# A change to a kernel

A Trainium2 kernel in Tile. Each change is traced through the code before it is run; then its result is given, and at the end why.

## The inputs

From the reference program:

~~~python
D_MODEL = 2048
BATCH = 1
SEQ = 256
DEPTH = 1
MIX_WIDTH = D_MODEL
DIFF_WIDTH = MIX_WIDTH // 2
MLA_WIDTH = MIX_WIDTH - DIFF_WIDTH
DH_DIFF = 64
DV_DIFF = 2 * DH_DIFF
H_DIFF = DIFF_WIDTH // DV_DIFF
QK_NOPE = 128
QK_ROPE = 64
QK_HEAD = QK_NOPE + QK_ROPE
V_MLA = 128
H_MLA = MLA_WIDTH // V_MLA
Q_LORA = 512
KV_LORA = 256
ROPE_THETA = 10000.0
D_FF = ((8 * D_MODEL + 3 * 256 - 1) // (3 * 256)) * 256
REL_BUCKETS = 32
REL_MAX_DIST = 128
Q_BLOCK = 128
EPS = 1e-6
Q_DIFF_COLS = H_DIFF * 2 * DH_DIFF
K_DIFF_COLS = H_DIFF * 2 * DH_DIFF
V_DIFF_COLS = H_DIFF * DV_DIFF
IN_COLS = Q_DIFF_COLS + K_DIFF_COLS + V_DIFF_COLS + Q_LORA + KV_LORA + QK_ROPE
CONV_WIDTH = D_MODEL // 2
CONV_K = 3
HEAD_DIM = 128
ATTN_WIDTH = D_MODEL // 2
N_HEADS = ATTN_WIDTH // HEAD_DIM
D_FF_2 = 4 * D_MODEL
BLOCK_Q = 128
SPLIT_SIZES = (CONV_WIDTH, CONV_WIDTH, CONV_WIDTH,
               ATTN_WIDTH, ATTN_WIDTH, ATTN_WIDTH,
               N_HEADS, D_MODEL, D_MODEL)
def setup_inputs(seed=0):
    out = dict(first_inputs(seed))
    for name, value in second_inputs(seed + 1).items():
        if name != "x":
            out[name + "_2"] = value
    return out
def setup_inputs(seed=0):
    import zlib
    import numpy as np
    out = dict(_drawn_inputs(seed))
    spreads = {}
    factors = {'g_norm1': 8.0,
     'g_q_diff': 8.0,
     'g_k_diff': 8.0,
     'lambda_vecs': 8.0,
     'g_subln': 8.0,
     'g_q_a': 8.0,
     'g_kv_a': 8.0,
     'g_q_mla': 8.0,
     'g_k_mla': 8.0,
     'g_norm2': 6.931,
     'g_mix_2': 3.077,
     'b_gate_2': 8.0,
     'g_mlp_2': 15.387,
     'g_final_2': 7.314,
     'b_f_2': 4.275}
    for name, (base, spread) in spreads.items():
        noise = np.random.default_rng([zlib.crc32(name.encode()), seed]).standard_normal(out[name].shape)
        drawn = base * np.exp(spread * noise) if base else spread * noise
        out[name] = __import__('jax').numpy.asarray(drawn.astype(out[name].dtype))
    for name, factor in factors.items():
        out[name] = (out[name] * factor).astype(out[name].dtype)
    return out
~~~

## The kernel

This version passes the check below. Parts that the changes do not touch are left out, as marked.

~~~python
import math
from collections import deque
from contextlib import ExitStack
import numpy as np
import concourse.bass as bass
import concourse.tile as tile
from concourse import mybir
F32 = mybir.dt.float32
F32R = mybir.dt.float32r
AF = mybir.ActivationFunctionType
ALU = mybir.AluOpType
AX = mybir.AxisListType
P = 128
S = 256
D = 2048
EPS = 1e-6
H = 8
LAMBDA_INIT = 0.8 - 0.6 * math.exp(-0.3 * 0)
# ... lines 19 to 28 stand in the diff
    cst[:, C_ID:C_ID + P] = np.eye(P)
    cst[:, C_TRI:C_TRI + P] = i[:, None] <= i[None, :]
    cst[:, C_ONE:C_ONE + P] = 1.0
    cst[:, C_CAUS:C_CAUS + P] = np.where(i[None, :] <= i[:, None], 0.0, -1e30)
    pos = np.arange(S, dtype=np.float32)
    inv = (np.float32(1.0) / np.float32(10000.0) ** (np.arange(0, 64, 2, dtype=np.float32) / np.float32(64)))
    ang = (pos[:, None] * inv.astype(np.float32)[None, :]).astype(np.float32)
# ... lines 36 to 46 left out
    return {"cst": cst, "hot": hot, "flip": flip}
class Buffers:
    def __init__(self, pool, shape, n, name, dtype=F32):
        self.pool, self.shape, self.name, self.dtype = pool, shape, name, dtype
        self.q, self.at, self.low, self.count, self.closing = deque(range(n)), {}, n, 0, None
    def get(self, dtype=None):
        assert self.q, f"out of {self.name}"
        i = self.q.popleft()
        self.low = min(self.low, len(self.q))
        self.count += 1
        if not isinstance(i, int):
            self.at[id(i)] = i, i
            return i
        t = self.pool.tile(self.shape, dtype or self.dtype, name=f"{self.name}{i}_{self.count}", tag=f"{self.name}{i}")
        self.at[id(t)] = i, t
        return t
    def put(self, t):
        i = self.at.pop(id(t))[0]
        if self.closing and not isinstance(i, int):
            self.check()
        else:
            self.q.append(i)
    def lend(self, views):
        self.q.extend(views)
    def retire(self, then):
        self.q = deque(i for i in self.q if isinstance(i, int))
        self.closing = then
        self.check()
    def check(self):
        if self.closing and all(isinstance(i, int) for i, _ in self.at.values()):
            self.closing()
            self.closing = None
class Banks:
    def __init__(self, banks, name):
        self.q, self.name, self.low = deque(banks), name, len(banks)
    def get(self):
        assert self.q, f"out of {self.name}"
        v = self.q.popleft()
        self.low = min(self.low, len(self.q))
        return v
    def put(self, v):
        self.q.append(v)
class Task:
# ... lines 90 to 97 left out
    def drain(self):
        while not self.done:
            self.step()
class Chunk:
    def __init__(self, w, row, nkt, col, n, lhs, done, need=None, after=None):
        self.w, self.row, self.nkt, self.col, self.n = w, row, nkt, col, n
# ... lines 104 to 110 stand in the diff
        m = per(i)
        out += o[:m]
        o = o[m:]
        out.append(w)
    return out + o
class Kernel:
    def __init__(self, tc, I, out, ctx):
        self.tc, self.nc, self.I, self.out = tc, tc.nc, I, out
        pool = ctx.enter_context(tc.tile_pool(name="sb", bufs=1))
        psum = ctx.enter_context(tc.tile_pool(name="ps", bufs=1, space=bass.MemoryType.PSUM))
        dram = ctx.enter_context(tc.tile_pool(name="dr", bufs=1, space=bass.MemoryType.DRAM))
        self.pool, self.dram = pool, dram
# ... lines 123 to 129 stand in the diff
        self.tp = Banks(banks[4:6], "transpose banks")
        self.att = Banks(banks[6:8], "attention banks")
        self.cst = pool.tile([P, N_CST], F32, name="cst")
        self.ident = self.cst[:, C_ID:C_ID + P]
        self.ones = self.cst[:, C_ONE:C_ONE + P]
# ... lines 135 to 142 stand in the diff
        return self.pool.tile([P, n], F32, name=name or f"sm{self.small_n}")
    def task(self, gen):
        t = Task(gen)
        self.side.append(t)
        return t
    def tick(self):
        for t in list(self.side):
            t.step()
        self.side = [t for t in self.side if not t.done]
    def drain(self, *tasks):
        for t in tasks:
            t.drain()
    def mm(self, out, lhsT, rhs, start=True, stop=True):
        self.nc.tensor.matmul(out, lhsT, rhs, start=start, stop=stop)
    def tr(self, out, in_):
        n = in_.shape[0]
        self.nc.tensor.transpose(out, in_, self.cst[:n, C_ID:C_ID + n])
    def rsqrt(self, out, ss, n, scale=None):
        nc = self.nc
        w = out.shape[-1]
        k = 1.0 if scale is None else 1.0 / scale ** 2
        nc.vector.tensor_scalar(out, ss, k / n, k * EPS, op0=ALU.mult, op1=ALU.add)
        nc.gpsimd.tensor_tensor(out, out, self.mhalf[:, :w], op=ALU.pow)
    @staticmethod
    def actv(slot):
        return slot.rearrange("p (h k t) -> p h k t", h=2, k=4)
# ... lines 169 to 337 stand in the diff
        nc = self.nc
        if sec in (2, 5):
            bb = self.nats.get()
            self.row_bcast(bb, self.I["b_ada"], sec * D + k0 * P, 512)
        yield
        ps = self.att.get()
        if sec in (2, 5):
            self.mm(ps, self.ones, acc)
            nc.vector.tensor_tensor(self.gt(k0 // 4), ps, bb, op=ALU.add)
            self.nats.put(bb)
        else:
            for j in range(nkt):
                self.mm(ps[:, j:j + 1], acc[:, j * P:(j + 1) * P], self.ones[:, 0:1])
            b = self.colB[:, 16 * sec + k0:16 * sec + k0 + nkt]
            dst = self.mod[:, sec, k0:k0 + nkt]
            nc.vector.tensor_tensor(dst, ps[:, :nkt], b, op=ALU.add)
            if sec in (1, 4):
                gr = R_G1 if sec == 1 else R_G2
                nc.vector.scalar_tensor_tensor(dst, dst, 1.0, self.colA[:, gr + k0:gr + k0 + nkt],
# ... lines 357 to 362 stand in the diff
        nc = self.nc
        v = self.actv(slot)
        if scale is None:
            a, b = kts[0], kts[-1] + 1
            src = ps[:, :(b - a) * P].rearrange("p (k t) -> p k t", t=P)
            nc.scalar.copy(v[:, 0, a:b], src)
            nc.vector.tensor_tensor(v[:, 1, a:b], src, v[:, 0, a:b].bitcast(F32), op=ALU.subtract)
            return
        for i, kt in enumerate(kts):
            src = ps[:, i * P:(i + 1) * P]
            nc.scalar.activation(v[:, 0, kt], src, AF.Copy, scale=scale(kt))
            nc.vector.scalar_tensor_tensor(v[:, 1, kt], src, scale(kt), v[:, 0, kt].bitcast(F32),
                                           op0=ALU.mult, op1=ALU.subtract)
    def tr4(self, nat):
        ps = self.tp.get()
        for j in range(4):
            self.tr(ps[:, j * P:(j + 1) * P], nat[:, j * P:(j + 1) * P])
        return ps
    def nat_to_T(self, nat, slot, delay=1):
        for _ in range(delay):
            yield
        ps = self.tr4(nat)
        self.put_T(slot, ps)
        self.tp.put(ps)
    def sq_sum(self, src, out):
        j = self.nats.get()
        self.nc.scalar.activation(j[:, :src.shape[-1]], src, AF.Square, accum_out=out)
        self.nats.put(j)
    def norm(self, t, hT, gain=None, mod=None, prep=None):
        nc = self.nc
        ss, r = self.nss[:, t:t + 1], self.nr[:, t:t + 1]
        nc.vector.tensor_reduce(ss, self.ssp[:, t, :], axis=AX.X, op=ALU.add)
        self.rsqrt(r, ss, D)
        yield
        pend = []
        for c in range(5):
            if c < 4:
                xn = self.nats.get()
                xs = self.x[:, t, c * 512:(c + 1) * 512]
                if gain is not None:
# ... lines 403 to 405 left out
                pend.append(xn)
            if c > 0:
# ... lines 408 to 410 left out
                if mod is None:
                    self.put_T(slot, ps)
                else:
                    a, sh = mod
                    for j in range(4):
                        kt = 4 * (c - 1) + j
                        src, dst = ps[:, j * P:(j + 1) * P], xn[:, j * P:(j + 1) * P]
                        if j % 2:
                            nc.scalar.activation(dst, src, AF.Identity, scale=a[:, kt:kt + 1], bias=sh[:, kt:kt + 1])
                        else:
                            nc.vector.tensor_scalar(dst, src, a[:, kt:kt + 1], sh[:, kt:kt + 1], op0=ALU.mult, op1=ALU.add)
                    self.put_T(slot, xn)
                self.tp.put(ps)
                self.nats.put(xn)
            yield
    def start(self):
# ... lines 427 to 458 stand in the diff
        self.nss, self.nr = self.small(2, "nss"), self.small(2, "nr")
# ... lines 460 to 488 stand in the diff
            for c in range(4):
# ... lines 490 to 495 stand in the diff
            for t in range(2):
                xn = self.nats.get()
                nc.scalar.activation(xn, self.x[:, t, c * 512:(c + 1) * 512], AF.Copy, scale=self.nr[:, t:t + 1])
                ps = self.tr4(xn)
                nc.vector.tensor_copy(dst[:, :, t], ps.rearrange("p (k s) -> p k s", s=P))
                self.tp.put(ps)
                self.nats.put(xn)
            yield
    def tables(self):
        nc, I = self.nc, self.I
        hot, rel, flip = self.nats.get(), self.small(H, "rel"), self.nats.get()
        nc.gpsimd.dma_start(hot[:32, :], I["hot"])
        nc.gpsimd.dma_start(rel[:32], I["rel_bias"])
        nc.gpsimd.dma_start(flip[:, :256], I["flip"])
        gtail, lvs = flip[:, 256:384], self.nats.get()
        nc.gpsimd.dma_start(gtail[:, 0:64], I["g_q_mla"][0:1, P:192].broadcast_to([P, 64]))
# ... lines 512 to 519 stand in the diff
        self.att.put(ps)
        vec = self.dram.tile([H, 512], F32, name="vec")
        nc.gpsimd.dma_start(vec, hot[:H, :])
        self.nats.put(hot)
# ... lines 524 to 527 left out
        e2 = self.small(2, "e2")
        nc.vector.tensor_reduce(e2, pr.rearrange("p (a b) -> p a b", b=64), axis=AX.X, op=ALU.add)
        nc.scalar.activation(e2, e2, AF.Exp)
        nc.vector.scalar_tensor_tensor(self.lam, e2[:, 0:1], LAMBDA_INIT, e2[:, 1:2], op0=ALU.add, op1=ALU.subtract)
        self.nats.put(lvs)
        yield
        for t in range(2):
            cos, sin = flip[:, P + t * 64:P + t * 64 + 32], flip[:, P + t * 64 + 32:P + t * 64 + 64]
            for a in range(2):
                g1, g2 = gtail[:, a * 64:a * 64 + 32], gtail[:, a * 64 + 32:a * 64 + 64]
                nc.gpsimd.tensor_tensor(self.cg[:, a, t, 0:32], g1, cos, op=ALU.mult)
                nc.gpsimd.tensor_tensor(self.cg[:, a, t, 32:64], g2, cos, op=ALU.mult)
                nc.vector.scalar_tensor_tensor(self.sg[:, a, t, 0:32], g2, -1.0, sin, op0=ALU.mult, op1=ALU.mult)
                nc.gpsimd.tensor_tensor(self.sg[:, a, t, 32:64], g1, sin, op=ALU.mult)
        self.t5 = [self.slots.get() for _ in range(4)]
        hk = {}
        for h in range(H + 2):
# ... lines 545 to 547 left out
            if h > 1:
                g = h - 2
                ps = self.att.get()
                self.mm(ps[:, :384], flip[:, :P], hk[g][:, :384])
                nc.scalar.copy(self.t5[g // 2][:, (g % 2) * 384:(g % 2) * 384 + 384], ps[:, :384])
                self.att.put(ps)
                self.nats.put(hk[g])
            yield
        self.nats.put(flip)
    def t5_bias(self, h, t):
        o = (h % 2) * 384 + (P if t == 0 else 0)
# ... lines 559 to 565 stand in the diff
            self.h1[g] = [self.slots.get(F32R), self.slots.get(F32R)]
        for a in range(o, o + nkt, 2):
            h32 = self.nats.get()
            hv = h32.rearrange("p (k t s) -> p k t s", k=2, t=2)
            for j in range(2):
                kt = 4 * g + a + j
                nc.vector.tensor_scalar(h32[:, j * S:(j + 1) * S], src[:, a + j], self.mod[:, 1, kt:kt + 1],
                                        self.mod[:, 0, kt:kt + 1], op0=ALU.mult, op1=ALU.add)
            for t in range(2):
                v = self.actv(self.h1[g][t])
                nc.scalar.copy(v[:, 0, a:a + 2], hv[:, :, t])
                nc.vector.tensor_tensor(v[:, 1, a:a + 2], hv[:, :, t], v[:, 0, a:a + 2].bitcast(F32), op=ALU.subtract)
            self.nats.put(h32)
        if o + nkt == 4:
            self.slots.put(self.xnT[g])
    def phase_b(self):
        nc = self.nc
# ... lines 583 to 595 stand in the diff
                dst = self.proj[name][:, t * 512:t * 512 + n]
                if k0 == 0:
                    nc.scalar.copy(dst, ps)
                else:
                    nc.vector.tensor_tensor(dst, ps, dst, op=ALU.add)
                if k0 + nkt == 16:
                    self.proj_done(name, t)
            def after():
                if name == order[-1] and (k0 + nkt) % 4 == 0:
                    for s in self.h1[k0 // 4]:
                        self.slots.put(s)
            def lhs(t, kt):
# ... lines 608 to 614 stand in the diff
        elif t == 1 and name[0] in "qk":
            self.qk_tasks[name] = self.task(self.qk_norm(name))
        elif t == 1:
            self.v_done.add(name)
    def latent(self, name, t):
        nc = self.nc
        n, g, nk = (512, R_GQA, 4) if name == "cq" else (256, R_GKVA, 2)
        src = self.proj[name][:, t * 512:t * 512 + n]
        ss = self.lat[:, (0 if name == "cq" else 2) + t:(0 if name == "cq" else 2) + t + 1]
        self.sq_sum(src, ss)
        self.rsqrt(ss, ss, n)
        if name == "ckv":
            pe = self.proj[name][:, t * 512 + 256:t * 512 + 320]
# ... lines 628 to 632 left out
            nc.gpsimd.tensor_tensor(kp, kp, tmp[:, 0:64], op=ALU.add)
            self.nats.put(tmp)
        yield
        xn = self.nats.get()
        nc.scalar.activation(xn[:, :n], src, AF.Copy, scale=ss)
        yield
        ps = self.tp.get()
        for j in range(nk):
            self.tr(ps[:, j * P:(j + 1) * P], xn[:, j * P:(j + 1) * P])
        if name == "cq":
            slot = self.cqT[t] = self.slots.get(F32R)
            self.put_T(slot, ps, lambda kt: self.colA[:, g + kt:g + kt + 1])
        else:
            if t == 0:
                self.ckvT = self.slots.get(F32R)
            self.put_T(self.ckvT, ps, lambda kt: self.colA[:, g + kt % 2:g + kt % 2 + 1], kts=range(2 * t, 2 * t + 2))
        self.tp.put(ps)
        self.nats.put(xn)
        if t == 1:
            self.slots.put(self.proj[name])
    def qk_norm(self, name):
# ... lines 654 to 656 left out
        for t in range(2):
            src = self.proj[name][:, t * 512:(t + 1) * 512]
            sq = self.nats.get()
            nc.gpsimd.tensor_tensor(sq, src, src, op=ALU.mult)
            nc.vector.tensor_reduce(ss[:, t * 8:t * 8 + 8], sq.rearrange("p (a b) -> p a b", b=64), axis=AX.X, op=ALU.add)
            self.nats.put(sq)
        self.rsqrt(ss, ss, 64, scale=0.125 if name[0] == "q" else None)
        yield
        yield
        if name[0] == "k":
            for t in range(2):
                src = self.proj[name][:, t * 512:(t + 1) * 512].rearrange("p (a b) -> p a b", b=64)
                nc.vector.tensor_tensor(src, src, ss[:, t * 8:t * 8 + 8].unsqueeze(2).broadcast_to([P, 8, 64]), op=ALU.mult)
    def pipe(self, items, every=1):
# ... lines 671 to 685 left out
        ps = self.tp.get()
        for i, src in enumerate(pairs):
# ... lines 688 to 690 left out
        ps = self.tp.get()
# ... lines 692 to 696 left out
        ps = self.att.get()
# ... lines 698 to 701 left out
        ps = self.tp.get()
# ... lines 703 to 867 left out
    def phase_c(self):
        nc, I = self.nc, self.I
# ... lines 870 to 887 left out
        def need(t):
            self.drain(*self.latent_tasks)
# ... lines 890 to 909 left out
        c1 = []
        for pr in range(4):
            c1 += mk_q(pr).raws() + mk_kv(pr).raws()
        def mk_o(half, n):
            src = [self.aT, self.bT][half]
            def lhs(t, kt):
                v = self.actv(src[t, kt // 4])
                return v[:, 0, kt % 4], v[:, 1, kt % 4]
# ... lines 918 to 923 left out
            def need(t):
                if half:
                    self.drain(self.attention)
# ... lines 927 to 929 left out
        c2 = [r for n in range(4) for r in mk_o(0, n).raws()]
        c3 = [r for n in range(4) for r in mk_o(1, n).raws()]
# ... lines 932 to 944 left out
    def run_attention(self):
        items = [(h, t) for h in range(H) for t in range(2)]
# ... lines 947 to 954 left out
        return self.task(self.pipe([(d, range(9), d_ready, it) for it in items]
                                   + [(m, range(6), m_ready, it) for it in items]))
    def hT_lhs(self, hT):
        def lhs(t, kt):
            v = self.actv(hT[t, kt // 4])
            return v[:, 0, kt % 4], v[:, 1, kt % 4]
# ... lines 961 to 964 left out
    def ffn(self, hT, need, up, ups, d_ff, w_down, gate, last_after):
# ... lines 966 to 975 left out
        def downs(cs, last):
            def lhs(t, kt):
                v = self.actv(uT[t, cs[0] + kt // 4])
                return v[:, 0, kt % 4], v[:, 1, kt % 4]
            def need_u(t):
                self.drain(*[self.utask[t, c] for c in cs])
# ... lines 982 to 996 left out
        items = []
# ... lines 998 to 1003 left out
    def ffn1(self, hT, need):
        nc, I = self.nc, self.I
        lhs = self.hT_lhs(hT)
# ... lines 1007 to 1024 left out
    def ffn2(self, hT, need):
        nc, I = self.nc, self.I
        lhs = self.hT_lhs(hT)
# ... lines 1028 to 1038 left out
    def mixer(self, hT, need):
        nc, I = self.nc, self.I
        W = I["w_in_2"]
        lhs = self.hT_lhs(hT)
# ... lines 1043 to 1047 left out
        items = []
        def qk_chunk(i):
            nm = ("q", "k")[i // 2] + str(i % 2)
# ... lines 1051 to 1055 left out
        def v_chunk(i):
            def done(t, ps):
                a = i * 344
                while a < (i + 1) * 344:
                    b = min((i + 1) * 344, (a // 512 + 1) * 512)
                    src = ps[:, a - i * 344:b - i * 344]
                    if a < 1024:
                        nm = f"v{a // 512}"
# ... lines 1064 to 1079 left out
        for j in range(2):
# ... lines 1081 to 1094 left out
            def cb_after(st=st, j=j):
                st["task"].drain()
# ... lines 1097 to 1110 left out
        for n in range(4):
# ... lines 1112 to 1137 left out
            def co_need(t):
                self.drain(*self.conv_tasks)
# ... lines 1140 to 1149 left out
            def ao_need(t):
                self.fox.drain()
# ... lines 1152 to 1163 left out
        def m_lhs(t, kt):
            if kt % 4 == 0:
                self.mT_tasks[t, kt // 4].drain()
# ... lines 1167 to 1222 left out
        ps = self.att.get()
# ... lines 1224 to 1231 left out
    def fox_stages(self):
# ... lines 1233 to 1238 left out
        def s0(it, st):
# ... lines 1240 to 1251 left out
            nc.vector.tensor_scalar(dd[:, P:S], ps[:, :P], -1.0, self.cnat[:, 1, h:h + 1], op0=ALU.mult, op1=ALU.add)
            for t in range(2):
                nc.vector.scalar_tensor_tensor(dd[:, 2 * t * P:2 * t * P + P], caus, self.cnat[:, t, h:h + 1],
                                               ps[:, t * P:t * P + P], op0=ALU.add, op1=ALU.subtract)
            self.att.put(ps)
            self.dqk[h] = (qk, dd)
        def s1(it, st):
# ... lines 1259 to 1261 left out
            ps = self.att.get()
            self.mm(ps[:, :n], qk[:, t * P:(t + 1) * P], qk[:, S:S + n])
            L = dd[:, 0:P] if t == 0 else dd[:, P:P + S]
            nc.vector.scalar_tensor_tensor(L, ps[:, :n], P ** -0.5, L, op0=ALU.mult, op1=ALU.add)
            self.att.put(ps)
# ... lines 1267 to 1277 left out
        def s4(it, st):
# ... lines 1279 to 1282 left out
            self.att.put(ps)
            if t and h % 4 == 3:
                for nm in "qkv":
                    self.slots.put(qkv[f"{nm}{h // 4}"])
# ... lines 1287 to 1292 left out
    def final_norm(self, t, gains):
        nc = self.nc
        ss, r = self.nss[:, t:t + 1], self.nr[:, t:t + 1]
        nc.vector.tensor_reduce(ss, self.ssp[:, t, :], axis=AX.X, op=ALU.add)
# ... lines 1297 to 1301 left out
        yield
    def load_gain(self, name):
        s = [self.slots.get(), self.slots.get()]
        src = self.I[name]
        for i in range(2):
            self.row_bcast(s[i], src, i * 1024, 1024)
# ... lines 1308 to 1319 stand in the diff
        c1, c2, c3 = self.phase_c()
# ... lines 1321 to 1329 stand in the diff
            norms[2, t].drain()
        def need3(t):
            norms[3, t].drain()
        def need4(t):
# ... lines 1334 to 1340 stand in the diff
            self.add(its)
        self.pos = 0
        self.pump()
        self.run(b_items[0])
        self.run(b_items[1])
        self.t5_task = self.task(self.tables())
        for its in b_items[2:-1]:
            self.run(its)
# ... lines 1349 to 1360 stand in the diff
        self.free_gt()
# ... lines 1362 to 1386 stand in the diff
    def on_last(self, items, f):
        ch = [it for it in items if it[0] == "w"][-1][1]
        old = ch.done
        def done(t, ps):
            old(t, ps)
            f(t)
        ch.done = done
# ... lines 1394 to 1401 left out
_INS = ["x", "c", "rel_bias", "w_ada", "b_ada", "g_norm1", "w_in", "g_q_diff", "g_k_diff", "lambda_vecs", "g_subln",
        "g_q_a", "w_q_b", "g_kv_a", "w_kv_b", "g_q_mla", "g_k_mla", "w_out", "g_norm2", "w_gate", "w_up", "w_down",
        "g_mix_2", "w_in_2", "b_f_2", "b_gate_2", "conv_w_2", "w_conv_out_2", "w_attn_out_2", "w_mix_out_2",
        "g_mlp_2", "w_ff1_2", "w_ff2_2", "g_final_2"]
def kernel(**inputs):
# ... lines 1407 to 1415 left out
    for name, a in data.items():
        if name in _LAYERED:
            a = a.reshape(a.shape[1:])
        elif a.ndim == 1:
            a = a.reshape(1, -1)
        arrays[f"in_{name}_dram"] = a
        args[name] = nc.dram_tensor(f"in_{name}_dram", a.shape, _mybir.dt.from_np(a.dtype), kind="ExternalInput").ap()
    out = nc.dram_tensor("out_0_dram", (1, S, D), F32, kind="ExternalOutput").ap()
# ... lines 1424 to 1427 left out
~~~

## The check

Each version is built for the chip and then run in the instruction-level simulator with its race detector on. The run must end, and the outputs must be finite and agree with the reference within bounds. A version can fail by a data race, a semaphore race, a deadlock, NaN or inf, wrong values, a read of memory that it has not written, or a refusal by the build. The simulator fills memory that was never written with NaN and refuses most reads of bytes that still belong to an earlier tile. Tile gives a tile its slot at its first write; tiles of one tag take their slots in the order in which the code first writes them, while other ready work may be reordered; a deadlock over slots is found when the kernel is built.

## Change 1, to the kernel above

~~~diff
--- before.py
+++ after.py
@@ -19,10 +19,11 @@
 D_FF = 5632
 D_FF2 = 8192
 C_ID, C_TRI, C_ONE, C_CAUS, N_CST = 0, 128, 256, 384, 512
-R_C, R_G1, R_G2, R_GQA, R_GKVA, R_CONV, R_GQD, R_GKD, R_GSUB, R_GQM, R_GKM, N_ROWS = (
-    0, 16, 32, 48, 52, 54, 78, 79, 80, 81, 82, 83)
+R_G2, R_GQA, R_GKVA, R_CONV, R_GQD, R_GKD, R_GSUB, R_GQM, R_GKM, N_ROWS = (
+    0, 16, 20, 22, 46, 47, 48, 49, 50, 51)
+R_G1 = 64
 KG = [(0, 2), (2, 2), (4, 4), (8, 4), (12, 4)]
-N_SLOT, N_NAT, N_RING = 20, 7, 11
+N_SLOT, N_NAT, N_RAW, N_UNIT = 20, 7, 8, 7
 def shape_constants():
     cst = np.zeros((P, N_CST), np.float32)
     i = np.arange(P)
@@ -104,7 +105,7 @@
         self.lhs, self.done, self.need, self.after = lhs, done, need, after
         self.ps = [None, None]
     def raws(self):
-        return [("w", self, k, min(4, self.nkt - k)) for k in range(0, self.nkt, 4)]
+        return [("w", self, k) for k in range(0, self.nkt, 2)]
 def weave(ws, others, per):
     out, o = [], list(others)
     for i, w in enumerate(ws):
@@ -123,7 +124,8 @@
         self.x = pool.tile([P, 2, D], F32, name="x_res")
         self.slots = Buffers(pool, [P, 1024], N_SLOT, "slot")
         self.nats = Buffers(pool, [P, 512], N_NAT, "nat")
-        self.ring = Buffers(pool, [P, 2048], N_RING, "ring")
+        self.rawb = Buffers(pool, [P, 1024], N_RAW, "raw")
+        self.unitb = Buffers(pool, [P, 2048], N_UNIT, "unit", F32R)
         banks = [psum.tile([P, 512], F32, name=f"bank{i}") for i in range(8)]
         self.acc = Banks(banks[:3], "acc")
         self.adab = Banks(banks[3:4], "ada bank")
@@ -135,8 +137,8 @@
         self.tri = self.cst[:, C_TRI:C_TRI + P]
         self.side = []
         self.items, self.passed = [], deque()
-        self.n_dma = self.n_split = self.raws_live = self.units_live = 0
-        self.R, self.NB, self.early = 6, 4, False
+        self.n_dma = self.n_split = self.units_live = self.n_units = self.n_done = 0
+        self.NB, self.lead = 4, 1
         self.small_n = 0
     def small(self, n, name=None):
         self.small_n += 1
@@ -169,169 +171,129 @@
     def row_bcast(self, dst, ap2d, col, n):
         self.nc.gpsimd.dma_start(dst, ap2d[0:1, col:col + n].broadcast_to([P, n]))
     def add(self, items):
-        for it in items:
-            idx = len(self.items)
-            d = {"kind": it[0], "it": it, "buf": None, "units": [], "split": 0}
-            self.items.append(d)
-            if it[0] == "w":
-                _, ch, k, nk = it
-                for o in range(0, nk, 2):
-                    u = {"item": d, "off": o, "nk": min(2, nk - o), "ch": ch, "kt": k + o, "buf": None}
-                    d["units"].append(u)
-        return items
+        self.items += [{"it": it, "kind": it[0], "raw": None, "buf": None} for it in items]
     def pump(self):
         nc = self.nc
         while True:
             moved = False
-            while self.raws_live < self.R and self.n_dma < len(self.items) and self.ring.q:
+            while self.n_dma < len(self.items) and self.rawb.q:
                 d = self.items[self.n_dma]
-                d["buf"] = self.ring.get()
-                raw = d["buf"]
+                d["rawb"] = self.rawb.get()
                 if d["kind"] == "w":
-                    _, ch, k, nk = d["it"]
-                    w, row, col, n = ch.w, ch.row + k * P, ch.col, ch.n
+                    _, ch, k = d["it"]
+                    w, row, col, n, nk = ch.w, ch.row + k * P, ch.col, ch.n, 2
                 else:
                     _, sec, k0, nkt, r = d["it"]
-                    n = nkt * P
-                    nk = 2048 // n
+                    n, nk = nkt * P, 8 // nkt
                     w, row, col = self.I["w_ada"], r * nk * P, sec * D + k0 * P
-                d["raw"] = raw[:, :nk * n].rearrange("p (k n) -> p k n", n=n)
+                d["raw"] = d["rawb"][:, :nk * n].rearrange("p (k n) -> p k n", n=n)
                 nc.sync.dma_start(d["raw"], w[row:row + nk * P, col:col + n].rearrange("(k p) n -> p k n", p=P))
                 self.n_dma += 1
-                self.raws_live += 1
                 moved = True
-            while self.n_split < len(self.items):
+            while self.n_split < self.n_dma:
                 d = self.items[self.n_split]
-                if d["buf"] is None:
+                if d["kind"] == "a":
+                    self.passed.append((self.n_units, d))
+                elif self.units_live >= self.NB or not self.unitb.q:
                     break
-                if d["kind"] == "a":
-                    self.passed.append(d)
-                    if self.early:
-                        self.use_passed()
-                    self.n_split += 1
-                    moved = True
-                    continue
-                if self.units_live >= self.NB or not self.ring.q:
-                    break
-                u = d["units"][d["split"]]
-                d["split"] += 1
-                n, nk = u["ch"].n, u["nk"]
-                u["buf"] = self.ring.get(F32R)
-                v = u["buf"][:, :2 * nk * n].rearrange("p (h k n) -> p h k n", h=2, n=n)
-                u["v"] = v
-                src = d["raw"][:, u["off"]:u["off"] + nk]
-                nc.scalar.copy(v[:, 0], src)
-                nc.vector.tensor_tensor(v[:, 1], src, v[:, 0].bitcast(F32), op=ALU.subtract)
-                self.units_live += 1
-                if u is d["units"][-1]:
-                    self.n_split += 1
-                    self.ring.put(d["buf"])
-                    self.raws_live -= 1
+                else:
+                    n = d["it"][1].n
+                    d["buf"] = self.unitb.get()
+                    v = d["v"] = d["buf"][:, :4 * n].rearrange("p (h k n) -> p h k n", h=2, n=n)
+                    nc.scalar.copy(v[:, 0], d["raw"])
+                    nc.vector.tensor_tensor(v[:, 1], d["raw"], v[:, 0].bitcast(F32), op=ALU.subtract)
+                    self.units_live += 1
+                    self.n_units += 1
+                    self.rawb.put(d["rawb"])
+                self.n_split += 1
                 moved = True
             if not moved:
                 return
     def use_passed(self):
-        while self.passed:
-            self.ada_item(self.passed.popleft())
-    def unit_mm(self, u, t):
-        ch = u["ch"]
-        if u["kt"] == 0:
+        while self.passed and self.passed[0][0] <= self.n_done + self.lead:
+            self.ada_item(self.passed.popleft()[1])
+    def unit_mm(self, d, t):
+        _, ch, k = d["it"]
+        if k == 0:
             if ch.need:
                 ch.need(t)
             ch.ps[t] = self.acc.get()
         ps = ch.ps[t][:, :ch.n]
-        v = u["v"]
-        for i in range(u["nk"]):
-            kt = u["kt"] + i
-            hi, lo = ch.lhs(t, kt)
-            self.mm(ps, hi, v[:, 0, i], start=kt == 0, stop=False)
+        v = d["v"]
+        for i in range(2):
+            hi, lo = ch.lhs(t, k + i)
+            self.mm(ps, hi, v[:, 0, i], start=k + i == 0, stop=False)
             self.mm(ps, hi, v[:, 1, i], start=False, stop=False)
-            self.mm(ps, lo, v[:, 0, i], start=False, stop=kt == ch.nkt - 1)
-        if u["kt"] + u["nk"] == ch.nkt:
+            self.mm(ps, lo, v[:, 0, i], start=False, stop=k + i == ch.nkt - 1)
+        if k + 2 == ch.nkt:
             ch.done(t, ps)
             self.acc.put(ch.ps[t])
             if t == 1 and ch.after:
                 ch.after()
+        if t == 1:
+            self.unitb.put(d["buf"])
+            self.units_live -= 1
+            self.n_done += 1
+    def between(self):
+        self.pump()
+        self.use_passed()
+        self.pump()
+        self.tick()
     def run(self, items, head=0, tail=0):
-        steps = []
-        first = None
-        for it in items:
-            d = self.items[self.pos]
-            assert d["it"] is it
-            self.pos += 1
-            if d["kind"] == "a":
-                steps.append(("a", d))
-            else:
-                steps += [("u", u) for u in d["units"]]
-        n = len(steps)
-        blocks = []
-        i = 0
+        steps = self.items[self.pos:self.pos + len(items)]
+        assert all(d["it"] is it for d, it in zip(steps, items))
+        self.pos += len(items)
+        i, n = 0, len(steps)
         while i < n:
-            if i < head:
-                j = min(head, n)
-            elif i >= n - tail:
-                j = n
-            else:
-                j = i + 1
-            blocks.append(steps[i:j])
-            i = j
-        for b in blocks:
+            j = min(head, n) if i < head else n if i >= n - tail else i + 1
+            us = [d for d in steps[i:j] if d["kind"] == "w"]
             self.pump()
-            us = [s for s in b if s[0] == "u"]
             if len(us) > 1:
                 for t in range(2):
-                    for _, u in us:
-                        assert u["buf"] is not None
-                        self.unit_mm(u, t)
-                        if t == 1:
-                            self.release(u)
-                        self.pump()
-                        self.tick()
+                    for d in us:
+                        self.unit_mm(d, t)
+                        self.between()
             else:
-                for _, u in us:
-                    self.unit_mm(u, 0)
-                    self.unit_mm(u, 1)
-                    self.release(u)
-                    self.pump()
-                    self.tick()
-            for k, d in b:
-                if k == "a":
-                    while d in self.passed:
-                        self.ada_item(self.passed.popleft())
-                    self.pump()
-                    self.tick()
-    def release(self, u):
-        self.ring.put(u["buf"])
-        self.units_live -= 1
+                for d in us:
+                    self.unit_mm(d, 0)
+                    self.unit_mm(d, 1)
+                self.between()
+            i = j
+        self.use_passed()
     def ada_item(self, d):
         _, sec, k0, nkt, r = d["it"]
         nc = self.nc
-        raw, n = d["raw"], nkt * P
-        nk = 2048 // n
+        n, nk = nkt * P, 8 // nkt
+        kts = [(r * nk + j, d["raw"][:, j]) for j in range(nk)]
         last = (r + 1) * nk == 16
         if sec == 5:
             if r == 0:
                 self.gacc = self.nats.get()
             acc = self.gacc
-            for j in range(nk):
-                c = self.cpad[:, nk * r + j, 0:1]
-                if r == 0 and j == 0:
-                    nc.vector.tensor_scalar(acc, raw[:, j], c, None, op0=ALU.mult)
+            for kt, w in kts:
+                c = self.cpad[:, kt, 0:1]
+                if kt == 0:
+                    nc.vector.tensor_scalar(acc, w, c, None, op0=ALU.mult)
                 else:
-                    nc.vector.scalar_tensor_tensor(acc, raw[:, j], c, acc, op0=ALU.mult, op1=ALU.add)
+                    nc.vector.scalar_tensor_tensor(acc, w, c, acc, op0=ALU.mult, op1=ALU.add)
+            self.rawb.put(d["rawb"])
         else:
-            if r == 0:
+            self.ada_wait.append(d)
+            self.ada_kts += kts
+            if len(self.ada_kts) < 4:
+                return
+            if self.ada_kts[0][0] == 0:
                 self.aps = self.adab.get()
-            for j in range(nk):
-                kt = nk * r + j
-                q = 32 * (j % 4)
-                self.mm(self.aps[q:q + 32, :n], self.cpad[:, kt, :], raw[:, j], start=kt < 4, stop=kt >= 12)
+            for kt, w in self.ada_kts:
+                q = 32 * (kt % 4)
+                self.mm(self.aps[q:q + 32, :n], self.cpad[:, kt, :], w, start=kt < 4, stop=kt >= 12)
+            for e in self.ada_wait:
+                self.rawb.put(e["rawb"])
+            self.ada_wait, self.ada_kts = [], []
             if last:
                 acc = self.nats.get()
                 nc.scalar.copy(acc[:, :n], self.aps[:, :n])
                 self.adab.put(self.aps)
-        self.ring.put(d["buf"])
-        self.raws_live -= 1
         if last:
             self.ada_tasks[sec, k0] = self.task(self.ada_end(sec, k0, nkt, acc))
     def ada_end(self, sec, k0, nkt, acc):
@@ -357,6 +319,8 @@
                                                op0=ALU.add, op1=ALU.mult)
         self.att.put(ps)
         self.nats.put(acc)
+        if sec == 0:
+            self.make_h(k0, nkt)
     def gt(self, n):
         return self.gts[n // 2][:, (n % 2) * 512:(n % 2) * 512 + 512]
     def put_T(self, slot, ps, scale=None, kts=range(4), joint=True):
@@ -427,32 +391,36 @@
         nc, I = self.nc, self.I
         self.mhalf = self.small(32, "mhalf")
         self.cpad = self.pool.tile([P, 16, 32], F32, name="cpad")
-        rowA, rowB = self.nats.get(), self.nats.get()
-        nc.scalar.dma_start(rowA[0:16, :P], I["c"].rearrange("o (r p) -> (o r) p", p=P))
+        rowB = self.nats.get()
+        def rows(dma, t, r, name):
+            src = I[name]
+            while len(src.shape) > 2:
+                src = src.rearrange("a b c -> (a b) c")
+            src = src.rearrange("o (r p) -> (o r) p", p=P)
+            dma(t[r:r + src.shape[0], :P], src)
+        rows(nc.scalar.dma_start, rowB, 0, "c")
         nc.sync.dma_start(self.cst, I["cst"])
         for t in range(2):
             nc.sync.dma_start(self.x[:, t], I["x"][0, t * P:(t + 1) * P, :])
         nc.vector.memset(self.cpad, 0.0)
         nc.vector.memset(self.mhalf, -0.5)
-        def rows(r, name):
-            src = I[name]
-            while len(src.shape) > 2:
-                src = src.rearrange("a b c -> (a b) c")
-            src = src.rearrange("o (r p) -> (o r) p", p=P)
-            nc.gpsimd.dma_start(rowA[r:r + src.shape[0], :P], src)
-        rows(R_G1, "g_norm1")
-        nc.gpsimd.dma_start(rowB[0:96, :P], I["b_ada"].rearrange("o (r p) -> (o r) p", p=P))
-        rows(R_G2, "g_norm2")
-        rows(R_GQA, "g_q_a")
-        rows(R_GKVA, "g_kv_a")
-        rows(R_CONV, "conv_w_2")
-        rows(R_GSUB, "g_subln")
+        rowC = self.nats.get()
+        rows(nc.scalar.dma_start, rowC, 0, "g_norm1")
+        nc.scalar.dma_start(rowC[32:128, :P], I["b_ada"].rearrange("o (r p) -> (o r) p", p=P))
+        rowA = self.nats.get()
+        dma = nc.gpsimd.dma_start
+        rows(dma, rowA, R_G2, "g_norm2")
+        rows(dma, rowA, R_GQA, "g_q_a")
+        rows(dma, rowA, R_GKVA, "g_kv_a")
+        rows(dma, rowA, R_CONV, "conv_w_2")
+        rows(dma, rowA, R_GSUB, "g_subln")
         for c in range(2):
-            nc.gpsimd.dma_start(rowA[R_GQD:R_GQD + 1, c * 64:c * 64 + 64], I["g_q_diff"])
-            nc.gpsimd.dma_start(rowA[R_GKD:R_GKD + 1, c * 64:c * 64 + 64], I["g_k_diff"])
-        nc.gpsimd.dma_start(rowA[R_GQM:R_GQM + 1, :P], I["g_q_mla"][:, 0:P])
-        nc.gpsimd.dma_start(rowA[R_GKM:R_GKM + 1, :P], I["g_k_mla"][:, 0:P])
-        self.colA, self.colB = self.small(N_ROWS, "colA"), self.small(96, "colB")
+            dma(rowA[R_GQD:R_GQD + 1, c * 64:c * 64 + 64], I["g_q_diff"])
+            dma(rowA[R_GKD:R_GKD + 1, c * 64:c * 64 + 64], I["g_k_diff"])
+        dma(rowA[R_GQM:R_GQM + 1, :P], I["g_q_mla"][:, 0:P])
+        dma(rowA[R_GKM:R_GKM + 1, :P], I["g_k_mla"][:, 0:P])
+        self.colA = self.small(R_G1 + 16, "colA")
+        self.colB = self.small(96, "colB")
         self.gqk, self.gsub = self.small(2, "gqk"), self.small(1, "gsub")
         self.mod = self.pool.tile([P, 5, 16], F32, name="mod")
         self.ssp = self.pool.tile([P, 2, 4], F32, name="ssp")
@@ -460,29 +428,26 @@
         self.bf, self.lam = self.small(H, "bf"), self.small(1, "lam")
         self.cg = self.pool.tile([P, 2, 2, 64], F32, name="cg")
         self.sg = self.pool.tile([P, 2, 2, 64], F32, name="sg")
-        self.ada_tasks = {}
+        self.ada_tasks, self.ada_wait, self.ada_kts = {}, [], []
         ps = self.tp.get()
-        self.tr(ps[:, :16], rowA[:16, :P])
+        self.tr(ps[:, :16], rowB[:16, :P])
         nc.scalar.activation(self.cpad[:, :, 0], ps[:, :16], AF.Silu)
         self.tp.put(ps)
-        self.x_task = self.task(self.x_norm())
-        self.col_task = self.task(self.columns(rowA, rowB))
-    def columns(self, rowA, rowB):
-        nc = self.nc
-        yield
+        self.nats.put(rowB)
+        self.rowA = rowA
+        self.x_task = self.task(self.x_norm(rowC))
+    def columns(self):
+        nc = self.nc
         ps = self.tp.get()
-        self.tr(ps[:, :N_ROWS], rowA[:N_ROWS, :P])
-        self.tr(ps[:, P:P + 96], rowB[:96, :P])
-        nc.vector.tensor_copy(self.colA, ps[:, :N_ROWS])
-        nc.vector.tensor_copy(self.colB, ps[:, P:P + 96])
+        self.tr(ps[:, :N_ROWS], self.rowA[:N_ROWS, :P])
+        A = self.colA
+        nc.vector.tensor_copy(A[:, :N_ROWS], ps[:, :N_ROWS])
         self.tp.put(ps)
-        self.nats.put(rowA)
-        self.nats.put(rowB)
-        A = self.colA
+        self.nats.put(self.rowA)
         nc.vector.tensor_tensor(self.gqk[:, 0:1], A[:, R_GQD:R_GQD + 1], A[:, R_GKD:R_GKD + 1], op=ALU.mult)
         nc.vector.tensor_tensor(self.gqk[:, 1:2], A[:, R_GQM:R_GQM + 1], A[:, R_GKM:R_GKM + 1], op=ALU.mult)
         nc.vector.tensor_scalar(self.gsub, A[:, R_GSUB:R_GSUB + 1], 1.0 - LAMBDA_INIT, None, op0=ALU.mult)
-    def x_norm(self):
+    def x_norm(self, rowC):
         nc = self.nc
         self.xnT = [self.slots.get() for _ in range(4)]
         for t in range(2):
@@ -490,6 +455,15 @@
                 self.sq_sum(self.x[:, t, c * 512:(c + 1) * 512], self.ssp[:, t, c:c + 1])
             nc.vector.tensor_reduce(self.nss[:, t:t + 1], self.ssp[:, t, :], axis=AX.X, op=ALU.add)
             self.rsqrt(self.nr[:, t:t + 1], self.nss[:, t:t + 1], D)
+        for _ in range(3):
+            yield
+        ps = self.tp.get()
+        self.tr(ps[:, :16], rowC[:16, :P])
+        nc.tensor.transpose(ps[:, P:P + 96], rowC[32:128, :P], self.cst[32:128, C_ID + 32:C_ID + 128])
+        nc.vector.tensor_copy(self.colA[:, R_G1:R_G1 + 16], ps[:, :16])
+        nc.vector.tensor_copy(self.colB, ps[:, P:P + 96])
+        self.tp.put(ps)
+        self.nats.put(rowC)
         yield
         for c in range(4):
             dst = self.xnT[c].rearrange("p (k t s) -> p k t s", k=4, t=2)
@@ -512,8 +486,10 @@
         nc.gpsimd.dma_start(gtail[:, 64:128], I["g_k_mla"][0:1, P:192].broadcast_to([P, 64]))
         nc.gpsimd.dma_start(lvs[:, :256], I["lambda_vecs"].rearrange("o a b -> o (a b)").broadcast_to([P, 256]))
         nc.gpsimd.dma_start(self.bf, I["b_f_2"].broadcast_to([P, H]))
-        for _ in range(2):
+        for _ in range(6):
             yield
+        self.columns()
+        yield
         ps = self.att.get()
         self.mm(ps[:H, :], rel[:32, :H], hot[:32, :])
         nc.scalar.copy(hot[:H, :], ps[:H, :])
@@ -559,7 +535,7 @@
         return self.t5[h // 2][:, o:o + S]
     def make_h(self, k0, nkt):
         nc = self.nc
-        self.drain(self.x_task, self.col_task, self.ada_tasks[0, k0], self.ada_tasks[1, k0])
+        self.drain(self.x_task, self.ada_tasks[1, k0])
         g, o = k0 // 4, k0 % 4
         src = self.xnT[g].rearrange("p (k s) -> p k s", k=4)
         if o == 0:
@@ -583,13 +559,11 @@
         cols = {"q0": (0, 512), "q1": (512, 512), "k0": (1024, 512), "k1": (1536, 512), "v0": (2048, 512),
                 "v1": (2560, 512), "cq": (3072, 512), "ckv": (3584, 320)}
         order = ["cq", "ckv", "k0", "q0", "v0", "k1", "q1", "v1"]
-        self.proj, self.h1, made = {}, {}, set()
+        self.proj, self.h1 = {}, {}
         def mk(k0, nkt, name):
             col, n = cols[name]
             def need(t):
-                if k0 not in made:
-                    made.add(k0)
-                    self.make_h(k0, nkt)
+                self.ada_tasks[0, k0].drain()
             def done(t, ps):
                 if name not in self.proj:
                     self.proj[name] = self.slots.get()
@@ -608,7 +582,7 @@
                 v = self.actv(self.h1[k0 // 4][t])
                 return v[:, 0, k0 % 4 + kt], v[:, 1, k0 % 4 + kt]
             return Chunk(self.I["w_in"], k0 * P, nkt, col, n, lhs, done, need, after)
-        return [[mk(k0, nkt, nm).raws()[0] for nm in order] for k0, nkt in KG]
+        return [[r for nm in order for r in mk(k0, nkt, nm).raws()] for k0, nkt in KG]
     def proj_done(self, name, t):
         if name in ("cq", "ckv"):
             self.latent_tasks.append(self.task(self.latent(name, t)))
@@ -1308,12 +1282,12 @@
         return s, (lambda c: s[c // 2][:, (c % 2) * 512:(c % 2) * 512 + 512])
     def build(self):
         L = 6
-        held = [self.ring.get() for _ in range(2)]
-        self.nats.lend([r[:, i * 512:(i + 1) * 512] for r in held for i in range(4)])
-        self.R, self.NB = 5, 4
+        held = [self.unitb.get(F32) for _ in range(3)]
+        self.nats.lend([r[:, i * 512:(i + 1) * 512] for r in held[:2] for i in range(4)])
+        self.rawb.lend([held[2][:, i * 1024:(i + 1) * 1024] for i in range(2)])
         self.start()
         def ada(sec, k0, nkt):
-            return [("a", sec, k0, nkt, r) for r in range(nkt)]
+            return [("a", sec, k0, nkt, r) for r in range(2 * nkt)]
         def pair(a, b, g):
             return ada(a, 4 * g, 4) + ada(b, 4 * g, 4)
         gb = self.phase_b()
@@ -1321,9 +1295,9 @@
         mods = [ada(1, k0, nkt) + ada(0, k0, nkt) for k0, nkt in KG] + [ada(2, 0, 4) + ada(2, 4, 4)]
         b_items = [mods[0]] + [weave(w, m, lambda i: 1) for w, m in zip(gb, mods[1:])]
         rest = ada(2, 8, 4) + ada(2, 12, 4) + [i for g in range(4) for i in pair(4, 3, g)]
-        c1_items = weave(c1, rest[:16], lambda i: 2)
-        c2_items = weave(c2, rest[16:32], lambda i: 2)
-        c3_items = weave(c3, rest[32:], lambda i: 2)
+        c1_items = weave(c1, rest[:32], lambda i: 3)
+        c2_items = weave(c2, rest[32:64], lambda i: 2)
+        c3_items = weave(c3, rest[64:], lambda i: 2)
         h2, h3, h4 = {}, {}, {}
         norms = {}
         def need2(t):
@@ -1334,7 +1308,7 @@
             norms[4, t].drain()
         f1, sizes = self.ffn1(h2, need2)
         g2 = [i for g in range(4) for i in ada(5, 4 * g, 4)]
-        f1_items = weave(f1, g2, lambda i: 1 if i > 5 and i % 2 else 0)
+        f1_items = weave(f1, g2, lambda i: 1 if i > 11 and i % 2 else 0)
         z_items, mix_items = self.mixer(h3, need3)
         f2_items, _ = self.ffn2(h4, need4)
         for its in b_items + [c1_items, c2_items, c3_items, f1_items, z_items, mix_items, f2_items]:
@@ -1349,12 +1323,11 @@
         self.gts = [self.slots.get(), self.slots.get()]
         self.attention = self.run_attention()
         self.run(b_items[-1])
-        self.early = True
-        self.use_passed()
         self.run(c1_items)
         self.run(c2_items)
-        self.nats.retire(lambda: [self.ring.put(r) for r in held])
-        self.R, self.NB = 3, 7
+        self.nats.retire(lambda: [self.unitb.put(r) for r in held[:2]])
+        self.rawb.retire(lambda: self.unitb.put(held[2]))
+        self.NB = 7
         self.on_last(c3_items, lambda t: norms.__setitem__((2, t), self.task(self.norm(t, h2, mod=(self.mod[:, 4], self.mod[:, 3])))))
         self.run(c3_items, 0, L)
         self.acc.put(self.adab.get())
@@ -1362,25 +1335,25 @@
         self.gts = [self.slots.get(), self.slots.get()]
         gm = {}
         self.on_last(f1_items, lambda t: norms.__setitem__((3, t), self.task(self.norm(t, h3, gain=gm["f"]))))
-        n_last = len(f1_items) - 8
+        n_last = len(f1_items) - 16
         self.run(f1_items[:n_last], L, 0)
         gm["s"], gm["f"] = self.load_gain("g_mix_2")
         self.run(f1_items[n_last:], 0, L)
-        self.run(z_items[:8], L, 0)
+        self.run(z_items[:16], L, 0)
         self.free_slots(gm["s"])
-        self.run(z_items[8:])
+        self.run(z_items[16:])
         gm["s"], gm["f"] = self.load_gain("g_mlp_2")
         self.on_last(mix_items, lambda t: norms.__setitem__((4, t), self.task(self.norm(t, h4, gain=gm["f"]))))
         self.run(mix_items, 0, L)
-        self.run(f2_items[:8], L, 0)
+        self.run(f2_items[:16], L, 0)
         self.free_slots(gm["s"])
-        n_last = len(f2_items) - 8
-        self.run(f2_items[8:n_last])
+        n_last = len(f2_items) - 16
+        self.run(f2_items[16:n_last])
         gs, gf = self.load_gain("g_final_2")
         self.on_last(f2_items, lambda t: norms.__setitem__((5, t), self.task(self.final_norm(t, gf))))
         self.run(f2_items[n_last:], 0, L)
         self.drain(norms[5, 0], norms[5, 1])
-        self.lows = {q.name: q.low for q in (self.slots, self.nats, self.ring, self.acc, self.tp, self.att)}
+        self.lows = {q.name: q.low for q in (self.slots, self.nats, self.rawb, self.unitb, self.acc, self.tp, self.att)}
     def free_slots(self, s):
         for v in s:
             self.slots.put(v)
~~~

### Trace

1. Hunks in diff order.
   - Row constants are renumbered: `R_G2`=0 to `R_GKM`=50, `N_ROWS`=51, `R_G1`=64. The ring (11 tiles of 2048) becomes `raw` (8 of 1024) and `unit` (7 of 2048, F32R).
   - `raws()` gives one item per two k-tiles.
   - `add`, `pump`, `use_passed`, `unit_mm`, `between` and `run` are rewritten. Passed ada items carry a tag `n_units`.
   - `ada_item` takes 1024-column raws and gathers four k-tiles before its matmuls.
   - `ada_end` calls `make_h` when `sec == 0`.
   - `start` loads rowB (c), rowC (g_norm1, b_ada) and rowA (the rest). `columns` becomes a plain method called by `tables`. `x_norm` now writes `colB` and `colA[:, 64:80]`.
   - `make_h` and `phase_b` shift their drains. `build` changes lends, weave counts and slices.

2. Space: the ring was 11·8192 = 90112 bytes per partition. The new pools are 8·4096 + 7·8192 = 90112 bytes. `colA` shrinks from 83 to 80 columns. No growth.

3. Raw shapes. For nkt=2, n=256 and nk=8//2=4, so 1024 columns; r runs 0..3 and covers 16 k-tiles. For nkt=4, n=512 and nk=2, again 1024 columns; r runs 0..7, also 16. Weight items hold nk=2 and n≤512, so at most 1024; units use 4·n ≤ 2048. These fit.

4. Row staging. rowA rows: G2 0–15, GQA 16–19, GKVA 20–21, conv 22–45, then 46 to 50 singly. All 51 rows read by `self.tr(ps[:, :N_ROWS], ...)` are written. rowC rows 0–15 and 32–127 are written, and only these are read. Data staging closes.

5. Is `nc.tensor.transpose(ps[:, P:P + 96], rowC[32:128, :P], self.cst[32:128, C_ID + 32:C_ID + 128])` legal? The identity block is 96 by 96 with ones on its diagonal, and data and identity both start at partition 32. The Trainium skill's matmul page allows start partitions 0/32/64/96 and gives `row_grp` as a mask of 32-row strips; it does not say that 96 rows from 32 are refused. The shapes agree; a builder limit here stays possible but unshown.

6. Ada quadrants. `q = 32 * (kt % 4)` with `start=kt < 4` opens one group per quadrant. By the PSUM page of the Trainium skill, zero regions are per bank and quadrant, so the four groups do not clear each other. For nkt=4, two items gather to four k-tiles before the matmuls; `ada_wait` returns both raws. Closed.

7. First pump, by hand. `held` takes three of seven units, leaving 4; `rawb.lend` adds two views, so 10 raws. `b_items[0]` is `ada(1,0,2) + ada(0,0,2)`, which is 8 items. The pump loads items 0–7 and appends each to `passed` with tag `n_units` = 0. Item 8 is a weight item; it splits, `n_units` becomes 1, and its raw returns. Item 9 gets tag 1, item 10 splits, item 11 gets tag 2.

8. First step of `run(b_items[0])`: `us` is empty, so `between()` is called. `use_passed` compares `self.passed[0][0] <= self.n_done + self.lead`, that is 0 ≤ 0 + 1. All eight tag-0 items are consumed in this single call, and the tag-1 item too. Item 3 is the last of section 1 and creates `ada_tasks[1, 0]`; item 7 creates `ada_tasks[0, 0]`. No tick has happened before this point, so both tasks exist before the first tick.

9. Order in `self.side`: `x_task` was made in `start()`, then the section-1 task, then the section-0 task. `tick` steps them in that order.

10. Who writes `colB` and the R_G1 columns before the section-1 task reads them? In `x_norm` the writes `nc.vector.tensor_copy(self.colA[:, R_G1:R_G1 + 16], ps[:, :16])` and `nc.vector.tensor_copy(self.colB, ...)` stand after `for _ in range(3): yield`. Tick 1 takes `x_task` to yield 1, tick 2 to yield 2, tick 3 to yield 3, and only its fourth step writes them.

11. The section-1 `ada_end` has one bare `yield` before its reads. Tick 1 takes it there. Tick 2 resumes it: `b = self.colB[:, 16 * sec + k0:...]`, then `tensor_tensor(dst, ps[:, :nkt], b, op=ALU.add)`, then `scalar_tensor_tensor` with `self.colA[:, gr + k0:gr + k0 + nkt]`, gr=64. At this point `x_task` has reached only yield 2, so neither tile has any write in program order.

12. Does a drain advance `x_task` first? `make_h` drains `x_task`, and it is called by the section-0 `ada_end`. That task comes after the section-1 task in the same tick, so the drain runs only after the reads are emitted. `b_items[1]`'s `need` calls come later still. `start` does not drain `x_task`, and the lines of `build` before `run(b_items[0])` that are printed make no tick.

13. `Task`'s body is left out. If it takes one step on creation, both tasks gain one step: tick 1 then puts `x_task` at yield 2 and the section-1 task at its reads. The gap is the same.

14. Could Tile's reordering repair it? Dependencies follow the traced accesses; a write traced after a read is held behind that read, not moved before it. So the read meets bytes that nothing wrote.

15. Remaining places. `columns()` is called inside `tables` after six yields. `latent` reads GQA only in the last projection group, many ticks later. `unitb.retire`-style returns go through `nats.retire` and `rawb.retire`, which wait for lent views. Nothing here is met earlier than step 11.

16. Weighing: the 96-row transpose is only a possible refusal. The early read of `colB` and of `colA[:, 64:66]` follows from the counts on every schedule, and comes within the second tick. The expected first failure is a read of memory never written.

Verdict before the run: it reads memory that it has not written, or goes out of bounds (chance of passing: 9 in 100).

### Result

The version was refused by the build.

~~~text
AssertionError: Matmult input 0 (cst_72) accesses 96 partitions starting at partition 32; an SBUF/PSUM operand of a non-DMA instruction must start at partition 0 (up to 128 partitions), 64 (up to 64) or 32 or 96 (up to 32)
  line 156, in drain: t.drain()
  line 101, in drain: self.step()
  line 96, in step: next(self.gen)
  line 462, in x_norm: nc.tensor.transpose(ps[:, P:P + 96], rowC[32:128, :P], self.cst[32:128, C_ID + 32:C_ID + 128])
~~~

## Trying a fix

The message refuses `cst_72` as input 0 of the transpose in `x_norm`: 96 partitions from partition 32, where a start at 32 permits 32. The change's `self.cst[32:128, ...]` is that operand, and `rowC[32:128, :P]` has the same span. The 96 `b_ada` rows need a start at 0. Moving them to columns `P:2 * P` of `rowC` does that, leaves the 16 `g_norm1` rows in place and lets `self.tr` choose the identity. Steps 10 to 12 hold too: only `make_h` drains `x_task`, from the section-0 `ada_end`, so the traceback fits the section-1 task having already read `colB` and `colA` ahead of their writes. A drain of `x_task` after the `yield` of `ada_end` puts the writes first, whatever the tick count.

~~~diff
--- before.py
+++ after.py
@@ -303,4 +303,5 @@
             self.row_bcast(bb, self.I["b_ada"], sec * D + k0 * P, 512)
         yield
+        self.drain(self.x_task)
         ps = self.att.get()
         if sec in (2, 5):
@@ -407,5 +408,5 @@
         rowC = self.nats.get()
         rows(nc.scalar.dma_start, rowC, 0, "g_norm1")
-        nc.scalar.dma_start(rowC[32:128, :P], I["b_ada"].rearrange("o (r p) -> (o r) p", p=P))
+        nc.scalar.dma_start(rowC[0:96, P:2 * P], I["b_ada"].rearrange("o (r p) -> (o r) p", p=P))
         rowA = self.nats.get()
         dma = nc.gpsimd.dma_start
@@ -460,5 +461,5 @@
         ps = self.tp.get()
         self.tr(ps[:, :16], rowC[:16, :P])
-        nc.tensor.transpose(ps[:, P:P + 96], rowC[32:128, :P], self.cst[32:128, C_ID + 32:C_ID + 128])
+        self.tr(ps[:, P:P + 96], rowC[:96, P:2 * P])
         nc.vector.tensor_copy(self.colA[:, R_G1:R_G1 + 16], ps[:, :16])
         nc.vector.tensor_copy(self.colB, ps[:, P:P + 96])
~~~

Both transposes then read written rows from partition 0, and the 512-column `rowC` holds both blocks without new space. The drain comes before `self.att.get()` and in the tick where `make_h` would drain `x_task` anyway; it takes one `nats` tile and one transpose bank at a time. What remains is a fault that the early refusal hid, such as too few split units in a block of six or slots running out after the earlier `make_h`. Chance of passing: 66 in 100.

The patched version passed the check.

The run confirms that this patch builds and passes in the simulator; it was not run on a chip. The start-0 operands cure the refusal. The drain was not run alone, so the early read of `colB` rests on the printed order, and that no left-out line drains `x_task` sooner is assumed. The drain puts the rest of `x_norm` before the section-1 reads, more order than its two copies need, though `make_h` would drain `x_task` in the same tick. Moving the two transposes with their copies above `for _ in range(3):` would also put the writes first; that was not run.

## Why change 1 failed

The rule that decides the case comes from the message: the start partition of a non-DMA operand limits how many partitions it may cover. Before the change, `b_ada` was staged in `rowB[0:96, :P]` and transposed by `self.tr(ps[:, P:P + 96], rowB[:96, :P])`, which starts at partition 0. For the second fault the rule is that a read must be traced after the write it depends on, since Tile orders accesses as they are traced.

On a chip. The build refuses this version, so no program exists and nothing reaches a chip.

The trace in hindsight. Step 5 went wrong. It had the exact line and asked the right question, then took agreeing shapes and a permitted start of 32 as enough and left the refusal "possible but unshown". The extent of 96 from that start was not tested. The Trainium skill's matmul page gives slices `32i:32i+32`, a hint; the limit itself comes from the message.

Steps 10 to 12 hold in the printed lines, but the build ended before that second fault could show, and the patched version mends both at once, so no run tested it alone. Step 16 ranked it first, though the builder checks an operand when the instruction is traced, and the traceback shows the refusal coming while `x_norm` was still being traced, before any run.

Step 7 also misread `weave`, whose `out += o[:m]` stands before `out.append(w)`. Item 8 is therefore an ada item with tag 0, item 9 is the weight item that splits, item 10 is an ada item with tag 1, and no raw is left for item 11 in the first pump. The call in step 8 thus consumes nine tag-0 items, not eight, and the tag-1 item; the order in steps 9 to 12 is unchanged by this.

To carry over. When a change moves rows of a staging tile so that a compute operand starts at a partition other than 0, check its start and its partition count together: by this message, 32 or 96 allow 32 partitions and 64 allows 64. Check that before run-time faults, since the build refuses it first.
